# A change to a kernel

A Trainium2 kernel in raw Bass. Each change is traced through the code before it is run; then its result is given, and at the end why.

## The inputs

From the reference program:

~~~python
D_MODEL = 1024
BATCH = 1
SEQ = 512
DEPTH = 1
DEC_BATCH = 8
DEC_SEQ = 16
PAST_LEN = 256
CHUNK = 64
Q_BLOCK = 128
ROPE_THETA = 10000.0
EPS = 1e-6
RET_HEADS = 4
RET_DK = D_MODEL // RET_HEADS
RET_DV = 2 * RET_DK
RET_W_QK = RET_HEADS * RET_DK
RET_W_V = RET_HEADS * RET_DV
DIFF_HEADS = 8
DIFF_DH = D_MODEL // (2 * DIFF_HEADS)
DIFF_DV = 2 * DIFF_DH
DIFF_W_QK = DIFF_HEADS * 2 * DIFF_DH
DIFF_W_V = DIFF_HEADS * DIFF_DV
N_BRANCHES = 2
IN_COLS = 2 * RET_W_QK + 2 * RET_W_V + 2 * DIFF_W_QK + DIFF_W_V + N_BRANCHES * D_MODEL
N_GROUPS = 4
EXPERTS_PER_GROUP = 4
N_EXPERTS = N_GROUPS * EXPERTS_PER_GROUP
TOP_K = 2
D_EXPERT = 512
kernel_name = 'hybrid_retention_diffattn_hmoe_stream_step'
~~~

The reference program's inputs, by name, type and shape:

~~~text
x_prompt: float32 [1, 512, 1024]
x_sample: float32 [8, 16, 1024]
c_prompt: float32 [1, 1024]
c_sample: float32 [8, 1024]
cache_diff_k: float32 [1, 8, 256, 8, 128]
cache_diff_v: float32 [1, 8, 256, 8, 128]
state_ret: float32 [1, 8, 4, 256, 512]
w_ada: float32 [1, 1024, 6144]
b_ada: float32 [1, 6144]
norm1_g: float32 [1, 1024]
w_in: float32 [1, 1024, 11264]
diff_qnorm_g: float32 [1, 64]
diff_knorm_g: float32 [1, 64]
diff_lambda_q1: float32 [1, 64]
diff_lambda_k1: float32 [1, 64]
diff_lambda_q2: float32 [1, 64]
diff_lambda_k2: float32 [1, 64]
diff_subln_g: float32 [1, 128]
w_br_ret: float32 [1, 2048, 1024]
w_br_diff: float32 [1, 1024, 1024]
w_out: float32 [1, 1024, 1024]
norm2_g: float32 [1, 1024]
w_group: float32 [1, 1024, 4]
b_group: float32 [1, 4]
w_expert_router: float32 [1, 1024, 16]
b_expert: float32 [1, 16]
w1: float32 [1, 16, 1024, 512]
w3: float32 [1, 16, 1024, 512]
w2: float32 [1, 16, 512, 1024]
~~~

## The kernel

This version passes the check below. Parts that the changes do not touch are left out, as marked.

~~~python
import math
from contextlib import ExitStack
from typing import NamedTuple
import numpy as np
import concourse.bass as bass
from concourse import mybir
F32 = mybir.dt.float32
F32R = mybir.dt.float32r
I32 = mybir.dt.int32
BF16 = mybir.dt.bfloat16
ALU = mybir.AluOpType
ACT = mybir.ActivationFunctionType
AX = mybir.AxisListType.X
P = 128
D_MODEL = 1024
# ... lines 16 to 21 left out
NT = (SEQ + DEC_B * DEC_L) // P
NP_T = SEQ // P
KT = D_MODEL // P
# ... lines 25 to 33 left out
W = 512
# ... lines 35 to 49 left out
    def __init__(self, eng, sem, base=0):
        self.eng, self.sem, self.base, self.n = eng, sem, base, 0
# ... lines 52 to 56 left out
def mm3(pe, out, s_hi, s_lo, m_hi, m_lo, start, stop):
    pe.matmul(out, s_hi, m_hi, start=start, stop=False)
    pe.matmul(out, s_hi, m_lo, start=False, stop=False)
    return pe.matmul(out, s_lo, m_hi, start=False, stop=stop)
# ... lines 61 to 96 left out
        before = [0] * NT
# ... lines 98 to 105 left out
def retention_order():
# ... lines 107 to 112 left out
    for h in range(RH + 1):
# ... lines 114 to 116 left out
        if h:
# ... lines 118 to 120 left out
            pieces.append(f"BR{h - 1}")
            banks += [(f"BR{h - 1}a", five), (f"BR{h - 1}b", five)]
# ... lines 123 to 127 left out
        ad, sp = unit()
# ... lines 129 to 134 left out
    pieces += ["GR1", "DQ0", "DK0"]
    banks += [("GR1", five), ("DQ0", five)]
    return Order(pieces, banks, jobs)
ROPE_ORDER = (0, 4, 1, 2, 3)
def phase_r(nc, io, K):
# ... lines 140 to 146 left out
    with ExitStack() as ctx:
        sem = lambda name: K.semaphore("r_" + name)
        many = lambda name, n: [sem(f"{name}{i}") for i in range(n)]
        raw, lo, hi = K.ring
        S = nc.alloc_sbuf_tensor_at("r_S", [P, 8, RDV], F32, offset=K.wts_at + 32768)
        ada_raw = [nc.alloc_sbuf_tensor_at("a_raw0", [P, KT, W], F32, offset=K.wts_at + 32768)]
        sb = Map(nc, K.phase_base, K.sbuf_end)
        K.acc_ret = sb("acc_ret", [P, NT, D_MODEL], F32)
        K.after_acc_ret = sb.at
# ... lines 156 to 175 left out
        uraw = sb("r_ada_raw", [P, KT, UW], F32)
# ... lines 177 to 179 left out
        cS = sb("a_cS", [P, KT, 32], F32)
        sel = sb("a_sel", [P, 16], F32)
        gT = sb("a_gT", [P, KT], F32)
        scl = sb("a_scl", [P, KT, 9], F32)
        shf = sb("a_shf", [P, KT, 9], F32)
# ... lines 185 to 188 left out
        xT = sa("a_xT", [P, KT, NT * P], F32)
        sq = sa("a_sq", [P, D_MODEL], F32, at=at_xT)
        c10 = sa("a_c10", [10, D_MODEL], F32)
        mid = sa("a_mid", [P, KT, P], F32)
        modA = sa("a_mod", [P, 4 * W], F32)
        ada_raw += [sa(f"a_raw{i}", [P, KT, W], F32) for i in range(1, 4)]
        pj = K.pj
# ... lines 196 to 223 left out
        for name in weights:
            for p in range(4):
                if name[:2] == "BR" and p % 2:
                    uses[name, p] = (pj_done, o.done[name + "ab"[p // 2], NT - 1])
                elif name[:2] not in ("BR", "DK") and p == 3:
# ... lines 229 to 249 left out
        def unit_cols(u):
            return slice((4 * W) + u * UW, (4 * W) + (u + 1) * UW)
        def quarter(q):
            return (slice(None), slice(4 * (q // NT), 4 * (q // NT) + 4), slice(q % NT * P, (q % NT + 1) * P))
        @block.sync
        def _(sp):
            def load_ada(i):
                src = w_ada[:, BEGIN[i] * W:(BEGIN[i] + 1) * W].rearrange("(k p) n -> p k n", p=P)
                for half in range(2):
                    ks = slice(4 * half, 4 * half + 4)
                    sp.dma_start(ada_raw[i][:, ks], src[:, ks]).then_inc(a_in[i], 16)
            def load_piece(name, p):
                n, h = o.piece[name, p], int(name[-1])
                if n >= 4:
                    sp.wait_ge(*uses[weights[n // 4 - 1], p])
                if name[:2] == "QK":
                    for c, col in enumerate((COL_RQ, COL_RK)):
                        src = w_in[p * 256:(p + 1) * 256, col + h * RDK:col + (h + 1) * RDK].rearrange("(k r) n -> r k n", k=2)
                        sp.dma_start(raw[:, p, :, c * RDK:(c + 1) * RDK], src).then_inc(loaded[p], 16)
                elif name[:2] == "BR":
                    sp.dma_start(raw[:, p], halves_of(io["w_br_ret"][0], h * RDV)[p]).then_inc(loaded[p], 16)
                else:
                    c0 = {"V": COL_RV + h * RDV, "G": COL_RG + h * RDV, "GR": COL_GATE + h * W, "DQ": COL_DQ, "DK": COL_DK}[name[:-1]]
                    sp.dma_start(raw[:, p], rows_of(w_in, c0)[p]).then_inc(loaded[p], 16)
# ... lines 274 to 340 left out
            for p in range(2):
                load_piece("QK0", p)
            load_ada(2)
            load_ada(3)
            for p in (2, 3):
                load_piece("QK0", p)
# ... lines 347 to 350 left out
            for i, name in enumerate(weights[1:]):
# ... lines 352 to 354 left out
                for p in range(4 if name != "DK0" else 3):
                    load_piece(name, p)
# ... lines 357 to 385 left out
                    elif was[:2] == "BR":
# ... lines 387 to 411 left out
        def _(pool):
            def split_lo(name, p):
                pool.wait_ge(hi_done, o.piece[name, p] + 1)
                pool.tensor_tensor(lo[:, p], raw[:, p], hi[:, p].bitcast(F32), ALU.subtract).then_inc(lo_done, 1)
# ... lines 416 to 449 left out
        def _(act):
# ... lines 451 to 454 left out
            cT = pj[4][:, 0:10 * KT].rearrange("p (k c) -> p k c", c=10)
# ... lines 456 to 467 left out
            def take_xT(q):
                act.wait_ge(xT_done, q + 1)
                act.activation(xT[quarter(q)], pj[q % 4][:].rearrange("p (k c) -> p k c", c=P), ACT.Copy).then_inc(xT_a, 1)
# ... lines 471 to 475 left out
            def hi_h(k):
                act.wait_ge(h_done, k + 1)
                act.activation(K.hT_hi[:, k], xT[:, k], ACT.Copy).then_inc(h_hi, 1)
            def split_hi(name, p):
                act.wait_ge(loaded[p], loads[name, p])
                act.activation(hi[:, p], raw[:, p], ACT.Copy).then_inc(hi_done, 1)
            def take(name, dst, func, done=None):
                for t in range(NT):
                    bank_done(act, name, t)
                    act.activation(dst(t), pj[t][:], func).then_inc(pj_free[t], 1)
# ... lines 486 to 489 left out
            def squares(h, t):
                bank, base = (X, RH * 0) if t == NP_T else (pj[t], 0)
# ... lines 492 to 520 left out
            for k in range(4, KT):
# ... lines 522 to 524 left out
            for h in range(RH + 1):
                first = f"QK{h}" if h < RH else "GR0"
                if h:
                    b = f"BR{h - 1}"
# ... lines 529 to 540 left out
                if h < RH:
                    follow = f"BR{h - 1}" if h else "V0"
# ... lines 543 to 547 left out
                else:
                    take(first, lambda t: qk[:, t].rearrange("p a c -> p (a c)"), ACT.Sigmoid)
                    split_hi(f"BR{h - 1}", 3)
# ... lines 551 to 565 left out
                for t in range(NT):
# ... lines 567 to 569 left out
                    act.activation(v[:, t], pj[t][:], ACT.Copy).then_inc(pj_free[t], 1)
# ... lines 571 to 582 left out
            for p in range(3):
                split_hi("DQ0", p)
            take("GR1", lambda t: v[:, t], ACT.Sigmoid)
            split_hi("DQ0", 3)
# ... lines 587 to 589 left out
        def _(dve):
# ... lines 591 to 599 left out
            for q in range(1, 2 * NT, 2):
                dve.wait_ge(xT_done, q + 1)
                dve.tensor_copy(xT[quarter(q)], pj[q % 4][:].rearrange("p (k c) -> p k c", c=P)).then_inc(xT_d, 1)
            def modulate(half):
                ks = slice(4 * half, 4 * half + 4)
                mT = X[:, 0:KT * 9].rearrange("p (s k c) -> p s k c", s=2, c=9)
# ... lines 606 to 608 left out
                dve.scalar_tensor_tensor(scl[:, ks], mT[:, 1], 1.0, bc(gT[:, ks].unsqueeze(2), [P, 4, 9]), ALU.add, ALU.mult) \
                   .then_inc(scaled, 1)
                dve.tensor_copy(shf[:, ks], mT[:, 0]).then_inc(scaled, 1)
# ... lines 612 to 616 left out
                def lo_h(k):
                    dve.wait_ge(h_hi, k + 1)
                    dve.tensor_tensor(K.hT_lo[:, k], xT[:, k], K.hT_hi[:, k].bitcast(F32), ALU.subtract).then_inc(h_lo, 1)
# ... lines 620 to 657 left out
            def split_v4(h):
# ... lines 659 to 661 left out
                dve.tensor_copy(v4_hi[:], pj[NP_T][:]).then_inc(v4_split, 1)
                dve.wait_ge(v4_split, 2 * h + 1)
                dve.tensor_tensor(v4_lo[:], pj[NP_T][:], v4_hi[:].bitcast(F32), ALU.subtract).then_inc(v4_split, 1)
# ... lines 665 to 668 left out
            def gated_o(h, t):
                dve.wait_ge(sumsq, h * NT + t + 1)
                if t < NP_T:
                    bank_taken(dve, f"G{h}", t)
                    dve.tensor_tensor(gate[:, t], pj[t][:], gate[:, t], ALU.mult).then_inc(pj_free[t], 1)
                else:
                    dve.tensor_tensor(gate[:, t], X[:], gate[:, t], ALU.mult).then_inc(x_free, 1)
            def lo_oT(h, t):
                dve.wait_ge(oT_hi_done, h * NT + t + 1)
                s = (slice(None), slice(None), slice(t * P, (t + 1) * P))
# ... lines 679 to 690 left out
            def add_branch(h, j, t):
                bank_done(dve, f"BR{h}" + "ab"[j], t)
                a = K.acc_ret[:, t, j * W:(j + 1) * W]
                if h == 0:
                    ins = dve.tensor_scalar(a, pj[t][:], st[:, 3, t:t + 1], None, ALU.mult)
                else:
                    ins = dve.scalar_tensor_tensor(a, pj[t][:], st[:, 3, t:t + 1], a, ALU.mult, ALU.add)
# ... lines 698 to 754 left out
            for j, name in enumerate(("GR0", "GR1")):
                src = (qk[:].rearrange("p t a c -> p t (a c)"), v)[j]
                for t in range(NT):
                    bank_taken(dve, name, t)
                    bank_taken(dve, f"BR{RH - 1}" + "ab"[j], t)
# ... lines 760 to 762 left out
        def _(pe):
            pe.wait_ge(s_ident, 32)
            pe.wait_ge(silu_done, 1)
            for k in range(KT):
                last = pe.transpose(pj[4][:, 10 * k:10 * k + 10], c10[:, k * P:(k + 1) * P], K.ident[0:10, 0:10])
            last.then_inc(cT_done, 1)
            pe.wait_ge(cT_taken, 2)
            def stay_busy(n):
                for i in range(n):
                    pe.matmul(pj[4][:, 0:P], K.ident[:], K.ident[:], start=True, stop=True)
            stay_busy(36)
            def ada(i):
# ... lines 775 to 777 left out
                for k in range(KT):
                    j = k % NH
                    last = pe.matmul(sm[i % 2][32 * j:32 * j + 32], cS[:, k], ada_raw[i][:, k], start=(k < NH), stop=(k >= KT - NH))
                last.then_inc(mod_done, 1)
            def turn_mod(i):
                pe.wait_ge(mod_copied, i + 1)
                pe.wait_ge(s_sel, 16)
                pe.wait_ge(s_bias, 16)
                if i == 2:
                    pe.wait_ge(scaled, 2)
                for a in range(4):
                    m = BEGIN[i] * 4 + a
                    at = 36 * (i % 2) + 9 * a
                    last = pe.matmul(X[:, at:at + 9], modA[:, m * P:(m + 1) * P], sel[:, 0:9], start=True, stop=True)
                last.then_inc(modT_done, 1)
            def turn_x(q):
                t = q % NT
                if t >= 3:
                    pe.wait_ge(xT_d, t - 2)
                else:
                    pe.wait_ge(xn_done, t + 1)
                if q >= 4:
                    if q % 2:
                        pe.wait_ge(xT_d, (q - 4) // 2 + 1 + 2)
                    else:
                        pe.wait_ge(xT_a, (q - 4) // 2 + 1)
                for a in range(4):
                    k = 4 * (q // NT) + a
                    last = pe.transpose(pj[q % 4][:, a * P:(a + 1) * P], x[:, t, k * P:(k + 1) * P], K.ident[:])
                last.then_inc(xT_done, 1)
            def small(*job):
                n = o.job[job]
                if n >= 2:
# ... lines 811 to 817 stand in the diff
                        p, kk = i // 2, i % 2
                        between(i)
                        if kk == 0:
                            pe.wait_ge(lo_done, o.piece[name, p] + 1)
                        if name == "QK0":
                            pe.wait_ge(h_lo, k + 1)
                        for t in range(NT):
                            if k == 0:
                                turn = o.turn[name + part, t]
                                if turn:
                                    pe.wait_ge(pj_free[t], turn)
                                if part:
# ... lines 830 to 836 stand in the diff
                            last.then_inc(used, 1)
            def unit(u):
                out = small("AD", u)
                pe.wait_ge(u_in, 16 * (u + 1))
                for k in range(KT):
                    j = k % NH
                    last = pe.matmul(out[32 * j:32 * j + 32, 0:UW], cS[:, k], uraw[:, k], start=(k < NH), stop=(k >= KT - NH))
                last.then_inc(sm_done, 1)
            def spread(u):
                job_taken(pe, "AD", u)
                out = small("SP", u)
                pe.matmul(out[0:9, 0:UW], sel[:, 0:9], mod[:, u % 2], start=True, stop=True).then_inc(sm_done, 1)
            def turn_qk(h, t):
                pe.wait_ge(roped, h * NT + ROPE_ORDER.index(t) + 1)
                out = small("T", h, t)
                for a in range(4):
                    last = pe.transpose(out[:, a * P:(a + 1) * P], qk[:, t, a // 2, (a % 2) * P:(a % 2 + 1) * P], K.ident[:])
                last.then_inc(sm_done, 1)
            def scores(h, j):
                for t in range(j, NP_T) if j < NP_T else (NP_T,):
                    job_taken(pe, "T", h, t)
                out = small("C", h, j)
                ke = slice(j * P, (j + 1) * P)
                qs = slice(j * P, SEQ) if j < NP_T else ke
                w = qs.stop - qs.start
                for d in range(2):
                    last = pe.matmul(out[:, 0:w], qkT[:, 2 + d, ke], qkT[:, d, qs], start=(d == 0), stop=(d == 1))
                last.then_inc(sm_done, 1)
            def values(h, i):
# ... lines 866 to 868 left out
                for j in range(i + 1):
# ... lines 870 to 872 left out
                    last = pe.matmul(pj[i][:], scT[:, c:c + P], v[:, j], start=(j == 0), stop=(j == i))
# ... lines 874 to 985 left out
            hT = (K.hT_hi, K.hT_lo)
            u = 0
            for h in range(RH + 1):
                if h == 0:
                    project("QK0", *hT, in_start)
                else:
                    project(f"QK{h}" if h < RH else "GR0", *hT, lambda i: in_qk(h - 1, u, i))
                    project(f"BR{h - 1}", oT_hi, oT_lo, lambda i: in_branch(u + 1, i))
# ... lines 994 to 1005 left out
            project("DQ0", *hT, lambda i: None)
DIFF_GROUPS = ("K0", "V0", "Q1", "K1", "V1", "GD0", "GD1", "BR0", "BR1")
RING_GROUPS = DIFF_GROUPS + ("WO0",)
STEPS = KT * NT
# ... lines 1010 to 1014 left out
class Attention:
# ... lines 1016 to 1034 left out
    def stream(self, h, after, every=4, count=DEC_B):
# ... lines 1036 to 1045 left out
    def rows_squared(self, h, a):
        t = h - STEPS * RING_GROUPS.index(("K0", "V0", "K1", "V1")[2 * self.i + a]) - 2
# ... lines 1048 to 1090 left out
class Experts:
    def __init__(self, nc, io, K, ctx, banks):
        self.io, self.K = io, K
        sem = lambda name: K.semaphore("m_" + name)
# ... lines 1095 to 1104 left out
        self.lo = [piece(f"lo{i}", at[i], F32R) for i in range(RING)]
# ... lines 1106 to 1108 left out
        self.hi = [piece(f"hi{i}", hi_at[i], F32R) for i in range(RING)]
# ... lines 1110 to 1115 left out
        self.xT = [[sb(f"m_xT{i}_{n}", [P, KT, P], F32R) for n in ("hi", "lo")] for i in range(2)]
        sb = Map(nc, wt + 32768, wt + 36864)
        last_aT = tuple(sb(f"m_aT_last_{n}", [P, 4, P], F32R) for n in ("hi", "lo"))
# ... lines 1119 to 1271 left out
    def run_act(self, act):
        R = self.rounds(act)
        with act.Fori(0, R) as r:
            def high_part(n):
# ... lines 1276 to 1280 left out
                act.activation(self.hi[self.slot(n)][:], self.raw[self.slot(n)][:], ACT.Copy).then_inc(self.hi_done, 1)
# ... lines 1282 to 1341 left out
    def run_dve(self, dve, R, places_of, shares, late_weights):
        kind = lambda t: 0 if t < NP_T else 1
        with dve.Fori(0, R) as r:
# ... lines 1345 to 1360 left out
            def low_part(n):
                s = self.slot(n)
                dve.wait_ge(self.hi_done, r * (PIECES - 4) + n - 4 + 1)
                dve.tensor_tensor(self.lo[s][:], self.raw[s][:], self.hi[s][:].bitcast(F32), ALU.subtract).then_inc(self.lo_done, 1)
# ... lines 1365 to 1373 left out
            def take_x(e):
                for k in range(2):
                    s = slice(4 * k, 4 * k + 4)
# ... lines 1377 to 1379 left out
            def low_y(i, j):
                s = slice(j * W, (j + 1) * W)
# ... lines 1382 to 1442 left out
            def finish(t):
                g, x, gate = self.gx[0][t][:], self.K.x1[:, t], self.gt2[:, kind(t)]
                dve.wait_ge(self.spread, r * NT + t + 1)
                for j, bank in enumerate(self.spread_banks(t)):
                    s = slice(j * W, (j + 1) * W)
# ... lines 1448 to 1459 left out
    def run_pe(self, pe):
        K = self.K
        R = self.rounds(pe)
        with pe.Fori(0, R) as r:
# ... lines 1464 to 1490 left out
            def up(n, p, out, e):
                pe.wait_ge(*self.piece_low(r, n))
                hi, lo = (self.hi0[p], self.lo0[p]) if n < 4 else (self.hi[self.slot(n)], self.lo[self.slot(n)])
                for kk in range(2):
                    k = 2 * p + kk
                    last = mm3(pe, out[:], self.xT[e % 2][0][:, k], self.xT[e % 2][1][:, k], hi[:, kk], lo[:, kk], k == 0, k == KT - 1)
                last.then_inc(self.used, 1)
            def down(e, p):
# ... lines 1499 to 1504 left out
                hi, lo = self.hi[self.slot(n)], self.lo[self.slot(n)]
                for kk in range(2):
                    k = 2 * (p % 2) + kk
                    last = mm3(pe, self.Y[j][:], self.aT[e][0][:, k], self.aT[e][1][:, k], hi[:, kk], lo[:, kk], k == 0, k == 3)
# ... lines 1509 to 1548 left out
            def spread(i, t):
                pe.wait_ge(self.ot_done, r * 2 + i + 1)
                pe.wait_ge(self.y_lo_done, r * 4 + 2 * i + 2)
                for j, bank in enumerate(self.spread_banks(t)):
                    s = slice(j * W, (j + 1) * W)
# ... lines 1554 to 1569 left out
def phase_d(nc, io, K):
# ... lines 1571 to 1576 left out
    with ExitStack() as ctx:
        sem = lambda name: K.semaphore("d_" + name)
        many = lambda name, n: [sem(f"{name}{i}") for i in range(n)]
        raw, lo, hi = K.ring
# ... lines 1581 to 1593 left out
        oT1 = [sb(f"d_oT1_{n}", [P, HH, NT * P], F32R, at=at + j * HH * NT * P * 4) for j, n in enumerate(("hi", "lo"))]
# ... lines 1595 to 1599 left out
        oT0 = [sb(f"d_oT0_{n}", [P, HH, NT * P], F32R, at=at + j * HH * NT * P * 4) for j, n in enumerate(("hi", "lo"))]
# ... lines 1601 to 1626 left out
        mT = [[sb("g_mT_hi0", [P, KT, P], F32R), sb("g_mT_lo0", [P, KT, P], F32R)]]
        sb = Map(nc, K.wts_at + 32768, K.wts_at + 49152)
        mT.append([sb("g_mT_hi1", [P, KT, P], F32R), sb("g_mT_lo1", [P, KT, P], F32R)])
        h2T = [sb(f"g_h2T{i}", [P, KT, P], F32) for i in range(2)]
        K.h2 = sb("g_h2", [P, NT, D_MODEL], F32, at=base + 20480)
# ... lines 1632 to 1639 left out
        K.x1 = sb("g_x1", [P, NT, D_MODEL], F32)
        K.wgt = sb("g_wgt", [P, 2, NT], F32)
        K.rounds = sb("g_rounds", [P, 4], I32)
        wr = sb("g_wr", [P, KT, 20], F32)
# ... lines 1644 to 1648 left out
        s1 = sb("g_s1", [P, 8, NT], F32)
        A = sb("g_A", [P, 2, NT, NE], F32)
        Atot = sb("g_Atot", [P, NE], F32)
        Asum = sb("g_Asum", [P, NT, NE], F32)
        prod = sb("g_prod", [P, NT, NE], F32)
        gst = sb("g_st", [P, 6, 8], F32)
        K.after_small = sb.at
        sb = Map(nc, at + 16384, at + 20480)
        gains = sb("d_gains", [P, 2, DDH], F32)
        lv = sb("d_lv", [P, 4, DDH], F32)
        sb = Map(nc, at + 20480, at + 24576)
        mp_in = sb("d_mask_p_in", [P, P + CHUNK], F32)
        ms_in = sb("d_mask_s_in", [P, 3 * P], F32)
        pj = K.pj
        B = [ctx.enter_context(nc.psum_tensor(f"d_B{i}", [P, W], F32)) for i in range(3)]
        loaded, hi_done, lo_done, used = many("w_loaded", 4), sem("w_hi_done"), sem("w_lo_done"), sem("w_used")
        pj_done, pj_free = sem("pj_done"), many("pj_free", NT)
        done, free = sem("small_done"), many("small_free", 3)
        rope_in, lam_in, mask_in, mask_set = map(sem, ("rope_in", "lambda_in", "masks_in", "masks_set"))
        spilled, acc_in, kc_in, vc_in = sem("acc_ret_spilled"), sem("acc_ret_in"), sem("kc_in"), many("vc_in", 2)
        krow_out, vrow_out = sem("krow_out"), sem("vrow_out")
        squared, reduced, roped = map(sem, ("squared", "reduced", "roped"))
        nmax_done, A_done, osq, normed = map(sem, ("nmax_done", "A_done", "o_squared", "o_normed"))
        qB_zero, qB_done, ATs_zero, snmax_done, sA_done = map(
            sem, ("qB_zero", "qB_done", "ATs_zero", "snmax_done", "sA_done"))
        oT_hi_done, link, lam_exp, lam_sum, fin = map(sem, ("oT_hi_done", "dve_link", "lam_exp", "lam_sum", "acc_done"))
        o_loaded, o_hi_done, o_lo_done = many("out_w_loaded", 4), sem("out_w_hi_done"), sem("out_w_lo_done")
        x_in, gt1_in, mods_in, small_in = map(sem, ("x_in", "gt1_in", "mods_in", "small_in"))
        m_turned, m_hi, w_done, x1_done, x1_sq, x1_var, x1_std = map(
# ... lines 1678 to 1684 stand in the diff
        group = RING_GROUPS.index
        kind = lambda t: 0 if t < NP_T else 1
        half_of = lambda j: slice(j * W, (j + 1) * W)
        LAST = len(DIFF_GROUPS) + 1
        def out_bank(t, j):
            return 2 * (t % 2) + j
        def out_turn(t, j):
            return 2 * t + 2 - j
        def turned_bank(t, a):
            return pj[4] if t < NP_T - 1 or a == 0 else B[t - 3]
        def piece_source(name, p):
            i = int(name[-1])
            if name[:2] == "WO":
                return rows_of(io["w_out"][0], i * W)[p]
            if name[:2] == "BR":
                return rows_of(io["w_br_diff"][0], i * W)[p]
            col = {"Q": COL_DQ, "K": COL_DK, "V": COL_DV, "GD": COL_GATE + D_MODEL}[name[:-1]]
            return rows_of(w_in, col + i * W)[p]
        def piece_number(name, p):
            return 4 * group(name) + p - 3
        def piece_used(eng, name, p):
            if p < 3:
                eng.wait_ge(used, 3 * group(name) + p + 1)
            else:
                bank_done(eng, name, NT - 1)
        def bank_done(eng, name, t):
            eng.wait_ge(pj_done, group(name) * NT + t + 1)
        def bank_taken(eng, name, t):
            eng.wait_ge(pj_free[t], (group(name) if name != "Q0" else -1) + 2)
# ... lines 1714 to 1721 left out
        def norm_index(i, a):
            return 2 * i + a
        def exp_of(u, m):
            return E[:, u % 2] if m == 0 else E[:, 2] if u % 2 == 0 else vc[:, 1, 0]
        def unit_of(u):
            return u // HH, u % HH, (u // HH + 1) * P
        @block.sync
        def _(sp):
            def load_piece(name, p):
                if group(name):
                    piece_used(sp, DIFF_GROUPS[group(name) - 1], p)
                sp.dma_start(raw[:, p], piece_source(name, p)).then_inc(loaded[p], 16)
            def cached(ap, i, b):
                return ap[0, b].rearrange("l h d -> l (h d)")[:, i * W:(i + 1) * W].rearrange("(k p) c -> p k c", p=P)
            def load_kc(i, b):
                if b:
                    job_done(sp, "K", i, b - 1, 1)
                elif i:
                    job_done(sp, "K", 0, DEC_B - 1, 1)
                sp.dma_start(kc[:], cached(io["cache_diff_k"], i, b)).then_inc(kc_in, 16)
            def load_vc(i, j):
                if j:
                    job_done(sp, "V", i, j - 1)
                for e in range(2):
                    sp.dma_start(vc[:, e], cached(io["cache_diff_v"], i, 2 * j + e)).then_inc(vc_in[e], 16)
            def send_rows(name, i, src, out):
                flat = lambda ap: ap.rearrange("l h d -> l (h d)")[:, i * W:(i + 1) * W]
                sp.dma_start(flat(io[f"o_{name}_p"][0, 0]).rearrange("(t p) c -> p t c", p=P), src[:, 0:NP_T]).then_inc(out, 16)
# ... lines 1750 to 1756 stand in the diff
            for j, name in enumerate(("q1", "k1", "q2", "k2")):
                sp.dma_start(lv[:, j], io["diff_lambda_" + name].broadcast_to([P, DDH])).then_inc(lam_in, 16)
            sp.dma_start(lam[:, 5:6], io["csign"]).then_inc(lam_in, 16)
# ... lines 1760 to 1765 stand in the diff
                name, m = place(s)
                for half in halves:
                    i = half.i
                    b = half.keys_turned(s)
                    if some(b) and (b + 1 < DEC_B or i == 0):
                        load_kc(*((i, b + 1) if b + 1 < DEC_B else (1, 0)))
                    j = half.s_valued(s)
                    if some(j) and j + 1 < DEC_B // 2:
                        load_vc(i, j + 1)
                    if half.combined(s) == U - 1:
                        sp.wait_ge(A_done, (i + 1) * U)
                        load_vc(i, 0)
                    if half.rows_turned(s, 1) == NT - 1:
                        sp.wait_ge(roped, (norm_index(i, 1) + 1) * NT)
                        send_rows("k", i, rows[1], krow_out)
                    if name == ("Q1", "GD0")[i] and m == 4:
                        for t in range(NT):
                            bank_taken(sp, f"V{i}", t)
                        send_rows("v", i, v[i], vrow_out)
                if s % 10 == 9 and (name != "BR1" or s % STEPS < 20):
                    load_piece(RING_GROUPS[group(name) + 1], s % STEPS // 10)
                if name == "BR0" and m == 5:
                    job_done(sp, "O", 0, NT - 1)
                    job_done(sp, "V", 1, DEC_B // 2 - 1)
                    sp.wait_ge(vrow_out, 64)
                    sp.dma_start(acc[:, :, 0:W], io["acc_ret_d"][:, :, 0:W]).then_inc(acc_in, 16)
                if name == "BR0" and m == 10:
                    sp.dma_start(acc[:, :, W:], io["acc_ret_d"][:, :, W:]).then_inc(acc_in, 16)
# ... lines 1794 to 1812 left out
            for p in (2, 3):
                load_piece("WO0", p)
# ... lines 1815 to 1832 left out
        def _(pool):
            def block_q(i):
# ... lines 1835 to 1837 left out
                for m in range(2):
                    r = slice(m * DDH, (m + 1) * DDH)
# ... lines 1840 to 1847 left out
            pool.tensor_copy(mp[:], mp_in[:]).then_inc(mask_set, 1)
            pool.tensor_copy(ms[:], ms_in[:]).then_inc(mask_set, 1)
            def low_part_out(p):
                n = piece_number("WO0", p)
                pool.wait_ge(lo_done, n)
                pool.wait_ge(hi_done, n + 1)
                pool.tensor_tensor(lo[:, p], raw[:, p], hi[:, p].bitcast(F32), ALU.subtract).then_inc(lo_done, 1)
            for i in range(2):
                block_q(i)
            for q in range(4):
                pool.wait_ge(o_hi_done, q + 1)
                pool.tensor_tensor(o_lo[:, q], o_raw[:, q], o_hi[:, q].bitcast(F32), ALU.subtract).then_inc(o_lo_done, 1)
                if q > 0:
                    low_part_out(q - 1)
            low_part_out(3)
            for p in range(4):
                pool.wait_ge(moe.hi0_done, p + 1)
                pool.tensor_tensor(moe.lo0[p][:], moe.raw0[p][:], moe.hi0[p][:].bitcast(F32), ALU.subtract).then_inc(moe.lo0_done, 1)
            pool.wait_ge(w_done, 2 * NT)
            for i in range(2):
                pool.memset(moe.xe[i][:], 0.0).then_inc(moe.xe_zero, 1)
            pool.memset(moe.w_slot[:], 0.0).then_inc(moe.w_zero, 1)
            moe.run_pool(pool)
        @block.scalar
        def _(act):
            def split_hi(name, p):
                act.wait_ge(loaded[p], 16 * (group(name) + (p == 3)))
                act.activation(hi[:, p], raw[:, p], ACT.Copy).then_inc(hi_done, 1)
# ... lines 1876 to 1882 stand in the diff
                job = norm_index(i, a) * NT + t
                bank_taken(act, "QK"[a] + str(i), t)
                if job >= 2:
                    act.wait_ge(reduced, job - 1)
                if t < 2 and job >= NT:
                    act.wait_ge(roped, job - t)
                act.activation(tmp[:, t % 2], rows[a][:, t], ACT.Square).then_inc(squared, 1)
            def take(name, t, dst):
                bank_done(act, name, t)
                act.activation(dst[:, t], pj[t][:], ACT.Copy).then_inc(pj_free[t], 1)
            def take_tile(name, t):
                if name == "K0":
                    take_rows(0, 1, t)
                elif name == "V0":
                    take("V0", t, v0)
                elif name == "Q1":
                    take_rows(1, 0, t)
                elif name == "K1":
                    take_rows(1, 1, t)
                elif name == "V1":
                    if t == 0:
                        act.wait_ge(spilled, 16)
                    take("V1", t, v1)
                elif name == "GD0":
                    take("GD0", t, sg[:, :, 0:W])
                elif name == "GD1":
                    take("GD1", t, sg[:, :, W:])
            def take_T(i, a, t):
# ... lines 1911 to 1941 left out
                    act.activation(kcT[:, :, k * P:(k + 1) * P], job_bank("K", i, b, k)[:].rearrange("p (h c) -> p h c", c=P),
                                   ACT.Copy).then_inc(job_free("K", i, b, k), 1)
            def s_exp(i, b):
                act.wait_ge(snmax_done, i * DEC_B + b + 1)
                if b:
                    job_done(act, "B", i, b - 1)
                else:
                    job_done(act, "P", i, U - 1)
                act.activation(Ps[:], job_bank("C", i, b)[:, 0:KEYS], ACT.Exp, bias=sms[:, 1:2],
                               accum_out=sms[:, 2:3]).then_inc(job_free("C", i, b), 1)
            def take_O(i, t):
                job_done(act, "O", i, t)
                if i == 0 and t == 0:
                    act.wait_ge(krow_out, 64)
                src = job_bank("O", i, t)[:]
                if t < NP_T:
                    act.activation(oT[i][0][:, :, t * P:(t + 1) * P], src.rearrange("p (h c) -> p h c", c=P), ACT.Copy).then_inc(oT_hi_done, 1)
                else:
                    act.activation(oT[i][0][:, :, SEQ:].rearrange("p h (j c) -> p h j c", c=32),
                                   src.rearrange("p (j h c) -> p h j c", h=HH, c=32), ACT.Copy).then_inc(oT_hi_done, 1)
            for t in range(NT):
                take_rows(0, 0, t)
            for s in range(STEPS * len(DIFF_GROUPS)):
                name, m = place(s)
                t = (s + NT - 1) % STEPS
                if s >= STEPS - NT + 1 and t < NT:
                    take_tile(DIFF_GROUPS[(s + NT - 1) // STEPS - 1], t)
                if name == "BR0" and 6 <= m < 6 + NT:
# ... lines 1970 to 1976 stand in the diff
                    act.activation(lam[:, 2:4], lam[:, 0:2], ACT.Exp).then_inc(lam_exp, 1)
                elif m in (7, 12, 17) and (name != "BR1" or m < 17):
                    split_hi(RING_GROUPS[group(name) + 1], (m - 7) // 5)
                if (name, m) in (("BR0", 17), ("BR1", 4), ("BR1", 9), ("BR1", 14)):
                    p = 0 if name == "BR0" else m // 5 + 1
                    act.wait_ge(o_loaded[p], 16)
                    act.activation(o_hi[:, p], o_raw[:, p], ACT.Copy).then_inc(o_hi_done, 1)
                for half in halves:
                    i = half.i
                    for a in range(2):
                        if some(half.rows_squared(s, a)):
                            square_rows(i, a, half.rows_squared(s, a))
                        if some(half.rows_turned(s, a)):
                            take_T(i, a, half.rows_turned(s, a))
                    if some(half.turned(s)):
                        take_A(i, half.turned(s))
                    if some(half.scored(s)):
                        for a in (1, 0):
                            exps(i, half.scored(s), a)
                    if some(half.valued(s - 3)):
                        n = half.valued(s - 3)
                        square_o(i, n, o[i][:, n // HH, n % HH * P:(n % HH + 1) * P])
                    if some(half.s_valued(s - 2)):
                        j = half.s_valued(s - 2)
                        square_o(i, U + j, o[i][:, NP_T, j * P:(j + 1) * P])
                    if some(half.keys_turned(s)):
                        take_keys(i, half.keys_turned(s))
                    if some(half.out_turned(s)):
# ... lines 2005 to 2055 left out
        def _(dve):
# ... lines 2057 to 2060 left out
            def constants_ready():
                dve.wait_ge(rope_in, 3 * 16)
                do(dve.tensor_scalar(gains[:, 0], gains[:, 0], SCALE, None, ALU.mult))
                for a in range(2):
                    for m in range(2):
                        for e in range(2):
                            h32 = slice(e * 32, (e + 1) * 32)
# ... lines 2068 to 2112 left out
                dve.tensor_reduce(sm[:, u % 4, 2 + m:3 + m], job_bank("S", i, u, m)[:, 0:unit_of(u)[2]], AX, ALU.max, negate=True) \
# ... lines 2114 to 2129 left out
                dve.tensor_scalar(o[i][:, t, h * P:(h + 1) * P], job_bank("P", i, u)[:, 0:P], sm[:, u % 4, 6:7], None, ALU.mult) \
# ... lines 2131 to 2164 left out
            def lo_O(i, t):
                dve.wait_ge(oT_hi_done, i * NT + t + 1)
                src, his, los = job_bank("O", i, t)[:], oT[i][0], oT[i][1]
                if t < NP_T:
                    s = (slice(None), slice(None), slice(t * P, (t + 1) * P))
# ... lines 2170 to 2174 left out
            def low_part(name, p):
                n = piece_number(name, p)
                dve.wait_ge(hi_done, n + 1)
                dve.tensor_tensor(lo[:, p], raw[:, p], hi[:, p].bitcast(F32), ALU.subtract).then_inc(lo_done, 1)
            constants_ready()
            for s in range(STEPS * len(DIFF_GROUPS)):
                name, m = place(s)
                norm = {"K0": (0, 0), "V0": (0, 1), "K1": (1, 0), "V1": (1, 1)}.get(name)
                turns = (9, 13, 14, 16, 18) if name == "K1" else (7, 9, 11, 13, 15)
                for half in halves:
# ... lines 2185 to 2193 left out
                        s_take_o(i, half.s_valued(s))
                    if some(half.s_scored(s - 3)):
                        s_scale(i, half.s_scored(s - 3))
                    if some(half.out_turned(s)):
                        lo_O(i, half.out_turned(s))
                    if some(half.s_turned(s)):
                        s_fold(i, half.s_turned(s))
                    b = half.s_scored(s)
                    if some(b):
                        s_maxima(i, b)
                        if i and b == 2:
                            o_variance(i, slice(0, U))
                        elif i and 3 <= b < 3 + NP_T:
                            o_norm(i, b - 3)
                    if half.s_valued(s - (4 if i else 8)) == DEC_B // 2 - 1:
                        o_variance(i, slice(U if i else 0, U + 4))
                        if i:
                            o_norm(i, NP_T)
                    if i == 0 and s in O_NORM:
                        o_norm(0, O_NORM.index(s))
                if norm:
                    if 1 <= m <= NT:
                        head_squares(*norm, m - 1)
                    if m == (NT + 2 if name == "K1" else NT + 1):
                        head_root(*norm)
                    elif m == 2 and name == "K0":
                        lambda_sums()
                    elif m == 16 and name == "K0":
# ... lines 2222 to 2228 stand in the diff
                if name == "BR1" and m == 0:
                    for t in range(NT):
                        bank_done(dve, "BR0", t)
                        dve.wait_ge(gate_done, t + 1)
                        dve.tensor_tensor(sg[:, t, 0:W], pj[t][:], sg[:, t, 0:W], ALU.mult).then_inc(pj_free[t], 1)
                    dve.wait_ge(acc_in, 16)
                    for t in range(NT):
                        bank_taken(dve, "BR0", t)
                        dve.tensor_tensor(acc[:, t, 0:W], acc[:, t, 0:W], sg[:, t, 0:W], ALU.add).then_inc(fin, 1)
            def merge(t):
                bank_done(dve, "BR1", t)
                dve.wait_ge(gate_done, t + 1)
                dve.tensor_tensor(sg[:, t, W:], pj[t][:], sg[:, t, W:], ALU.mult).then_inc(pj_free[t], 1)
                bank_taken(dve, "BR1", t)
                dve.tensor_tensor(acc[:, t, W:], acc[:, t, W:], sg[:, t, W:], ALU.add).then_inc(fin, 1)
            def lo_merged(t):
                for a in range(2):
                    k = slice(4 * a, 4 * a + 4)
                    dve.wait_ge(m_hi, 2 * t + a + 1)
                    dve.tensor_tensor(mT[t % 2][1][:, k], B[a][:].rearrange("p (k c) -> p k c", c=P), mT[t % 2][0][:, k].bitcast(F32),
                                      ALU.subtract).then_inc(free[a], 1)
            def add_out(t, j):
                b, n = out_bank(t, j), out_turn(t, j)
                dve.wait_ge(w_done, n)
                if n > 1:
                    dve.wait_ge(x1_done, n - 1)
                dve.tensor_tensor(gated[:, j], pj[b][:], gt1[:, kind(t), half_of(j)], ALU.mult).then_inc(pj_free[b], 1)
                dve.wait_ge(pj_free[b], LAST + t // 2 + 1)
                x = K.x1[:, t, half_of(j)]
                dve.tensor_tensor(x, x, gated[:, j], ALU.add).then_inc(x1_done, 1)
            def norm_x(t):
                c = slice(t, t + 1)
# ... lines 2261 to 2318 left out
            dve.wait_ge(total_done, 1)
# ... lines 2320 to 2347 left out
        def _(pe):
# ... lines 2349 to 2359 left out
            def scores(i, u):
# ... lines 2361 to 2366 left out
                part = [slice(m * DDH, (m + 1) * DDH) for m in range(2)]
# ... lines 2368 to 2394 left out
            def s_scores(i, b):
# ... lines 2396 to 2400 left out
                strips = [slice(32 * h, 32 * h + 32) for h in range(HH)]
# ... lines 2402 to 2437 left out
                    if some(half.valued(s)):
                        values(i, half.valued(s))
                    if some(half.s_valued(s)):
                        s_values(i, half.s_valued(s))
                    for a in range(2):
                        if some(half.rows_turned(s, a)):
                            turn_rows(i, a, half.rows_turned(s, a))
                    if some(half.out_turned(s)):
                        turn_out(i, half.out_turned(s))
                    if some(half.turned(s)):
                        turn(i, half.turned(s))
                    if some(half.s_turned(s)):
                        s_turn(i, half.s_turned(s))
                    if some(half.keys_turned(s)):
                        turn_keys(i, half.keys_turned(s))
                    if some(half.s_scored(s)):
                        s_scores(i, half.s_scored(s))
            def step(name, k, t):
                g, p, kk = group(name), k // 2, k % 2
                if k == 0:
                    pe.wait_ge(pj_free[t], g + 1)
                s = slice(t * P, (t + 1) * P)
                stands = (K.hT_hi, K.hT_lo)
                q = k
                if name[:2] == "BR":
                    stands, q = oT[k // HH], k % HH
                    if k % HH == 0:
                        job_taken(pe, "O", k // HH, t)
                last = mm3(pe, pj[t][:], stands[0][:, q, s], stands[1][:, q, s], hi[:, p, kk], lo[:, p, kk], k == 0, k == KT - 1)
# ... lines 2467 to 2472 stand in the diff
                    for t in range(NT):
                        attend(g * STEPS + k * NT + t)
                        if kk == 0 and t == 0 and piece_number(name, p) >= 0:
                            pe.wait_ge(lo_done, piece_number(name, p) + 1)
                        last = step(name, k, t)
                    if kk and k < KT - 1:
                        last.then_inc(used, 1)
            def turn_merged(t):
                pe.wait_ge(fin, NT + t + 1)
                for a in range(2):
                    pe.wait_ge(free[a], jobs.count[a] + t)
                    for c in range(4):
                        last = pe.transpose(B[a][:, c * P:(c + 1) * P], acc[:, t, (4 * a + c) * P:(4 * a + c + 1) * P], K.ident[:])
                    last.then_inc(m_turned, 1)
            def out_columns(t, j):
                b = out_bank(t, j)
                pe.wait_ge(pj_free[b], LAST + t // 2)
                for k in range(KT):
                    p, kk = k // 2, k % 2
                    if k % 4 == 0:
                        pe.wait_ge(free[k // 4], jobs.count[k // 4] + t + 1)
                    if kk == 0 and t == 0:
                        pe.wait_ge(*((o_lo_done, p + 1) if j else (lo_done, piece_number("WO0", p) + 1)))
                    w = (o_hi, o_lo) if j else (hi, lo)
                    last = mm3(pe, pj[b][:], mT[t % 2][0][:, k], mT[t % 2][1][:, k], w[0][:, p, kk], w[1][:, p, kk], k == 0, k == KT - 1)
                last.then_inc(w_done, 1)
            def turn_h2(t, a):
                q = 2 * t + a
# ... lines 2501 to 2511 left out
            def stay_busy(n):
                for i in range(n):
                    pe.matmul(pj[3][:, 0:P], K.ident[:], K.ident[:], start=True, stop=True)
            def logits(t):
# ... lines 2516 to 2519 left out
                for k in range(KT):
                    last = pe.matmul(B[2][:, t * 20:(t + 1) * 20], h2T[t % 2][:, k], wr[:, k], start=(k == 0), stop=(k == KT - 1))
# ... lines 2522 to 2529 left out
            for t in range(NT):
                for k in range(HH, KT):
# ... lines 2532 to 2534 left out
                    if t == NT - 1 and k == KT - 3:
# ... lines 2536 to 2561 left out
            pe.matmul(B[0][:, 0:NE], tri[:, P:2 * P], Atot[:], start=True, stop=True).then_inc(total_done, 1)
# ... lines 2563 to 2623 left out
    K = type("K", (), {})()
    K.sbuf_end = nc.sbuf_usable_end if not callable(nc.sbuf_usable_end) else nc.sbuf_usable_end()
# ... lines 2626 to 2628 left out
def program(nc, io, stop=None):
    with ExitStack() as ctx:
        K, sb = setup(nc)
# ... lines 2632 to 2634 left out
        K.semaphore = semaphore
        K.ident = sb("ident", [P, P], F32)
        K.g16 = sb("g16", [P, RH], F32)
        K.pj = [ctx.enter_context(nc.psum_tensor(f"pj{i}", [P, W], F32)) for i in range(NT)]
        K.wts_at = sb.at
        K.ring = (nc.alloc_sbuf_tensor_at("ring_raw", [P, 4, 2, W], F32, offset=K.wts_at),
                  nc.alloc_sbuf_tensor_at("ring_lo", [P, 4, 2, W], F32R, offset=K.wts_at),
                  nc.alloc_sbuf_tensor_at("ring_hi", [P, 4, 2, W], F32R, offset=K.wts_at + 16384))
        sb.at = K.hT_at = K.wts_at + 49152
        K.hT_hi = sb("hT_hi", [P, KT, NT * P], F32R)
        K.hT_lo = sb("hT_lo", [P, KT, NT * P], F32R)
        K.phase_base = sb.at
# ... lines 2647 to 2676 left out
~~~

## The check

Each version is built for the chip and then run in the instruction-level simulator with its race detector on. The run must end, and the outputs must be finite and agree with the reference within bounds. A version can fail by a data race, a semaphore race, a deadlock, NaN or inf, wrong values, a read of memory that it has not written, or a refusal by the build. The simulator fills memory that was never written with NaN and refuses most reads of bytes that still belong to an earlier tile.

## Change 1, to the kernel above

~~~diff
--- before.py
+++ after.py
@@ -811,7 +811,7 @@
                     pe.wait_ge(sm_free[n % 2], n // 2)
                 return sm[n % 2]
             def project(name, stat_hi, stat_lo, between):
-                parts = [("", range(KT))] if name[:2] != "BR" else [("a", range(4)), ("b", range(4))]
+                parts = [("", range(KT - (name == "DQ0")))] if name[:2] != "BR" else [("a", range(4)), ("b", range(4))]
                 for part, ks in parts:
                     for k in ks:
                         i = k + (4 if part == "b" else 0)
@@ -830,7 +830,7 @@
                                     job_taken(pe, "O", int(name[-1]), t)
                             s = slice(t * P, (t + 1) * P)
                             last = mm3(pe, pj[t][:], stat_hi[:, k, s], stat_lo[:, k, s], hi[:, p, kk], lo[:, p, kk],
-                                       k == 0, k == ks[-1])
+                                       k == 0, k == ks[-1] and name != "DQ0")
                             if k == ks[-1]:
                                 last.then_inc(pj_done, 1)
                         if kk and k != ks[-1]:
@@ -1678,7 +1678,7 @@
             sem, ("merged_turned", "merged_hi", "out_done", "x1_done", "x1_squared", "x1_var", "x1_std"))
         h2_done, h_turned, h_taken, logits_done = map(sem, ("h2_done", "h2_turned", "h2_taken", "logits_done"))
         shifted, exp_done, assigned, pos_done = map(sem, ("shifted", "exp_done", "assigned", "pos_done"))
-        counted, total_done, gate_done = sem("counted"), sem("total_done"), sem("gate_done")
+        counted, total_done, gate_done, q0_done = sem("counted"), sem("total_done"), sem("gate_done"), sem("q0_done")
         moe = Experts(nc, io, K, ctx, pj + B)
         block = ctx.enter_context(nc.Block())
         w_in = io["w_in"][0]
@@ -1750,7 +1750,6 @@
                 sp.dma_start(flat(io[f"o_{name}_s"][0].rearrange("b l h d -> (b l) h d")), src[:, NP_T]).then_inc(out, 16)
             def load_out(p):
                 sp.dma_start(o_raw[:, p], piece_source("WO1", p)).then_inc(o_loaded[p], 16)
-            load_piece("K0", 3)
             sp.dma_start(rope[:], io["rope_diff"]).then_inc(rope_in, 16)
             sp.dma_start(gains[:, 0], io["diff_qnorm_g"].broadcast_to([P, DDH])).then_inc(rope_in, 16)
             sp.dma_start(gains[:, 1], io["diff_knorm_g"].broadcast_to([P, DDH])).then_inc(rope_in, 16)
@@ -1760,6 +1759,8 @@
             sp.dma_start(gsub[:], io["diff_subln_g"].broadcast_to([P, DDV])).then_inc(lam_in, 16)
             sp.dma_start(mp_in[:], io["mask_p"]).then_inc(mask_in, 16)
             sp.dma_start(ms_in[:], io["mask_s"]).then_inc(mask_in, 16)
+            sp.wait_ge(q0_done, NT)
+            load_piece("K0", 3)
             sp.dma_start(io["acc_ret_d"], acc[:]).then_inc(spilled, 16)
             load_kc(0, 0)
             for s in range(STEPS * len(DIFF_GROUPS)):
@@ -1876,7 +1877,9 @@
             def take_rows(i, a, t):
                 if i and a and t == 0:
                     act.wait_ge(krow_out, 32)
-                if (i, a) != (0, 0):
+                if (i, a) == (0, 0):
+                    act.wait_ge(q0_done, t + 1)
+                else:
                     bank_done(act, "QK"[a] + str(i), t)
                 act.activation(rows[a][:, t], pj[t][:], ACT.Copy).then_inc(pj_free[t], 1)
             def square_rows(i, a, t):
@@ -1970,7 +1973,7 @@
                     bank_taken(act, "GD0", m - 6)
                     bank_taken(act, "GD1", m - 6)
                     act.activation(sg[:, m - 6], sg[:, m - 6], ACT.Sigmoid).then_inc(gate_done, 1)
-                if m == 2:
+                if m == (5 if name == "K0" else 2):
                     split_hi(name, 3)
                 if s == 13:
                     act.wait_ge(lam_sum, 1)
@@ -2222,7 +2225,7 @@
                         lambdas()
                     elif m in turns:
                         rotate(*norm, turns.index(m))
-                if m == 3:
+                if m == (6 if name == "K0" else 3):
                     low_part(name, 3)
                 elif m in (8, 13, 18) and name != "BR1":
                     low_part(RING_GROUPS[group(name) + 1], (m - 8) // 5)
@@ -2467,6 +2470,9 @@
                 if k == KT - 1:
                     last.then_inc(pj_done, 1)
                 return last
+            for t in range(NT):
+                s = slice(t * P, (t + 1) * P)
+                mm3(pe, pj[t][:], K.hT_hi[:, KT - 1, s], K.hT_lo[:, KT - 1, s], hi[:, 3, 1], lo[:, 3, 1], False, True).then_inc(q0_done, 1)
             for g, name in enumerate(DIFF_GROUPS[:-1]):
                 for k in range(KT):
                     p, kk = k // 2, k % 2
~~~

### Trace

1. The hunks in order.
- `project`: for `DQ0` the k range becomes `range(7)`, others stay `range(8)` or the two BR halves. This touches banks `pj[0..4]` and semaphores `used` and `pj_done` of phase R.
- `project`, matmul flags: for `DQ0`, `stop` is False at the last k.
- Phase D: a new semaphore `q0_done`.
- Sync queue: `load_piece("K0", 3)` moves behind the constant loads and behind `wait_ge(q0_done, NT)`.
- `take_rows`: tile set (0, 0) now waits for `q0_done >= t + 1`.
- ScalarE: `split_hi("K0", 3)` moves from m = 2 to m = 5.
- VectorE: `low_part("K0", 3)` moves from m = 3 to m = 6.
- TensorE in phase D: five `mm3` groups on `pj[t]` with k = 7, ring piece 3 half 1, `start=False`, `stop=True`, each raising `q0_done`.

2. Phase R, `project("DQ0", ...)`. `ks` is 0..6 and `ks[-1]` is 6. At k = 0 each `pj[t]` gets `start=True`. Then p, kk run (0,0), (0,1), (1,0), (1,1), (2,0), (2,1), (3,0). Is `used` raised the same number of times? The line is `if kk and k != ks[-1]`. It fires at k = 1, 3, 5, three times. Before, k = 7 was excluded and the same three fired. The loads of `DK0` pieces 0 to 2 therefore see the old counts, at the old places. `pj_done` is raised at k = 6 for five tiles, so its total is also unchanged.

3. Who could act on the now earlier `pj_done` of `DQ0`? The printed `uses[name, 3]` entry for `DQ0` would serve a load of `DK0` piece 3, but the loader runs `range(4 if name != "DK0" else 3)`, so phase R never issues it. Piece 3 of `raw`/`lo` (one address, `wts_at` + 12288 to 16384) and of `hi` (`wts_at` + 28672 to 32768) still hold `DQ0` at the end. Lines 587-589 of ScalarE are left out. No raw load of `DK0` piece 3 exists there for them to split.

4. Is the low half for k = 7 written before phase D reads it? At k = 6, kk is 0, and `pe.wait_ge(lo_done, o.piece[name, p] + 1)` is met. The subtraction writes `lo[:, p]`, both halves. It reads `hi[:, p]`, so that was finished too. TensorE has thus already waited for `hi[:, 3, 1]` and `lo[:, 3, 1]` on its own queue. `hT_hi` and `hT_lo` at k = 7 were read by every earlier `project` with k = 7, after the `h_lo` wait in `QK0`. They stay live, since K0's `step` reads them.

5. Does the sum continue rightly? The Trainium skill's PSUM page says a matmul without `first_mm` adds where the written bit is set, and that the bits survive across executes. In phase R, k = 0 with start covers all 512 columns of each `pj[t]` and sets the bits. `K.pj` is allocated once in `program` and used as `pj` in both phases. Phase D allocates B as separate tensors while `pj` is live. After `project("DQ0")` no further printed TensorE work writes `pj`. Lines 2349-2359, at the start of the TensorE body in phase D, are left out, and nothing printed shows a write there. ScalarE and VectorE writes do not change the bits anyway. `mm3` passes `start=False` first and `stop=True` last, so no partial sum is cleared. The page also says that `last_mm` has no effect, so on the chip the missing stop at k = 6 is harmless.

6. Is the operand index right? k = 7 gives p = 3, kk = 1. The new code uses `hi[:, 3, 1]`, `lo[:, 3, 1]` and `K.hT_hi[:, KT - 1, s]`. That is precisely the term that `range(7)` dropped. The order of the three products is kept, so the values match. The operands have the dtypes and shapes of `step`: 128 by 128 stationary and one 512-column bank as output.

7. The overwrite of piece 3. The new DMA writes `raw[:, 3]`, which is also `lo[:, 3]`. The queue runs `sp.wait_ge(q0_done, NT)` first. The increments hang on the third matmul of each of t = 0..4, and the skill's TensorE page says matmuls complete in program order. A value of 5 therefore means all 15 matmuls have read their operands. Could ScalarE overwrite `hi[:, 3]` earlier? `split_hi("K0", 3)` waits for `loaded[3] >= 16 * (0 + 1)`, met only by this DMA. `loaded[3]` receives no other DMA in phase D before the next group's piece. This closes.

8. The bank handover. For t = 0 `take_rows` waits for 1, for t = 4 it waits for 5. It then copies `pj[t]` and raises `pj_free[t]` to 1. K0's `step` at k = 0 waits for `pj_free[t] >= g + 1` = 1 before `start=True`. While ScalarE reads `pj[0]`, TensorE writes `pj[1]`, which is another bank. No collision follows. Later readers of `rows[0]` use `bank_taken` of Q0, value 1, or `roped`, all behind this copy.

9. Could the queue order close a cycle? TensorE issues the five groups before any K0 step, with no new wait. Sync then loads K0 piece 3, and its spill of `acc` and `load_kc(0, 0)` are only later. ScalarE finishes five `take_rows`, then reaches m = 5 and waits only for the load. On the way it squares rows, waiting for `reduced`, which VectorE's `head_squares` at m = 1..5 supplies before its m = 6. `place` is left out, so m may advance once per step or once per two steps. With either, the squares needed by VectorE come from ScalarE steps whose own waits are on earlier VectorE work. ScalarE never waits on K0's low part. TensorE needs `lo_done >= 1` at step 30 (k = 6, t = 0). VectorE's m = 6 falls at step 6 or 12, both before it.

10. Counts of `hi_done` and `lo_done`. `piece_number("K0", 3)` is 0, V0 piece 0 is 1. ScalarE order: K0 piece 3 at m = 5, V0 piece 0 at m = 7. VectorE order: m = 6, then m = 8. The `elif m in (8, 13, 18)` arm is not hidden by 6, and K0's m = 3 matches nothing. For later groups the values 2 and 3 stay. The step s = 13 exponential waits for `lam_sum`, produced at m = 2 in K0, before VectorE's new wait at m = 6.

11. `q0_done` itself has one producer, TensorE, five ordered increments, monotone waits of 1 to 5, and no clear. One more semaphore is drawn through `K.semaphore`, whose body is left out. The total cannot be formed from the printed names, so how near the limit is stays open.

12. Weighing. No fault was found. The riskiest access is the DMA into `raw[:, 3]`, aliased with the low part now read in phase D, and it is closed by `sp.wait_ge(q0_done, NT)`. The next is continued accumulation across the phase border, which rests on the bank staying untouched. The unprinted TensorE opening lines and the semaphore total are the remaining doubts. The forecast is a pass.

Verdict before the run: it passes the check (chance of passing: 88 in 100).

### Result

The version passed the check. It also gave the right result on a Trainium2 chip.

## Why change 1 passed

A near version failed with a data race:

~~~text
RaceCondition: Single-core race (core 0)
READ(ring_lo_52) without proper synchronization with prior op WRITE(ring_raw_51) that updates d_w_loaded3 to 16, but this READ only waited on d_w_loaded3 >= 0 since its last clear or decrement (16 increments before that are not counted). The prior op is SDMA packets on HWDGE queue of SP (qSPDynamicHW) engines 0,1,2,3,4,5,6,7,8,9,10,11,12,13,14,15 (#384 on engine 0).
[cut]
~~~

From that version to this one:

~~~diff
--- before.py
+++ after.py
@@ -1751,5 +1751,4 @@
             def load_out(p):
                 sp.dma_start(o_raw[:, p], piece_source("WO1", p)).then_inc(o_loaded[p], 16)
-            load_piece("K0", 3)
             sp.dma_start(rope[:], io["rope_diff"]).then_inc(rope_in, 16)
             sp.dma_start(gains[:, 0], io["diff_qnorm_g"].broadcast_to([P, DDH])).then_inc(rope_in, 16)
@@ -1761,4 +1760,6 @@
             sp.dma_start(mp_in[:], io["mask_p"]).then_inc(mask_in, 16)
             sp.dma_start(ms_in[:], io["mask_s"]).then_inc(mask_in, 16)
+            sp.wait_ge(q0_done, NT)
+            load_piece("K0", 3)
             sp.dma_start(io["acc_ret_d"], acc[:]).then_inc(spilled, 16)
             load_kc(0, 0)
@@ -1973,5 +1974,5 @@
                     bank_taken(act, "GD1", m - 6)
                     act.activation(sg[:, m - 6], sg[:, m - 6], ACT.Sigmoid).then_inc(gate_done, 1)
-                if m == 2:
+                if m == (5 if name == "K0" else 2):
                     split_hi(name, 3)
                 if s == 13:
@@ -2225,5 +2226,5 @@
                     elif m in turns:
                         rotate(*norm, turns.index(m))
-                if m == 3:
+                if m == (6 if name == "K0" else 3):
                     low_part(name, 3)
                 elif m in (8, 13, 18) and name != "BR1":
~~~

`project("DQ0")` now stops at k = 6, and phase D adds the missing k = 7 product with `start=False`. The easiest place to break is ring piece 3. By the code, `ring_raw` and `ring_lo` share the offset `K.wts_at`, so `load_piece("K0", 3)` overwrites `lo[:, 3, 1]`, which the five new groups read. For K0, `load_piece` skips `piece_used`, since `group("K0")` is 0, so its own wait gives no protection.

The moved load now follows `sp.wait_ge(q0_done, NT)`. Each of the five increments hangs on the third matmul of a tile, and the skill's TensorE page has matmuls complete in program order. A value of 5 therefore means every such read is over.

The near version issued the load first. Its message names a READ of `ring_lo_52` against the WRITE of `ring_raw_51` that takes `d_w_loaded3` to 16. The reader is likely a new TensorE matmul; the message does not name it. The rule comes from the message: the read had no wait that ordered it with the DMA.

`hi[:, 3]` was already safe: ScalarE's `take_rows(0, 0, t)` waits for `q0_done` up to 5 before `split_hi("K0", 3)`. Moving the splits to m = 5 and m = 6 orders nothing new. The sum continues because no printed TensorE work touches `pj` between the phases.

The trace in hindsight. The forecast was right. Step 7 decided it, with the byte overlap of step 3 behind it: piece 3 is 4096 bytes at 12288, and five increments guard 15 matmuls. Step 9 is false in "ScalarE never waits on K0's low part": `take_tile("K0", t)` reaches `bank_done`, and K0's `pj_done` comes only after TensorE's `lo_done >= 1`. That wait stands after ScalarE's m = 5 split, so no cycle forms. Steps 5 and 11 rested partly on left-out TensorE lines and on the `semaphore` body. The pass settles both doubts for this version: the sum survived the phase border, and the extra semaphore fitted. The separate chip result also shows the right sum there. The near version on a chip: not run.

To carry over. When a matmul is moved past a phase border, find every load that reuses its operand bytes, under an aliased tensor name too, and check that the loading queue waits for that matmul's completion.
